# Two-layer transformer trunk: feed-forward blocks around mixed RWKV and attention

A Trainium2 kernel in Tile, and a series of changes to it. Each change is traced through the code, then its result is given.

The hidden state, 512 tokens by 1024 features, stays transposed in eight fp32 SBUF tiles while each layer runs a feed-forward block, a mix block and a second feed-forward block. Large matmuls split each operand into a high and a low part and sum three products; from pair `n_first` on, `pair_in` forms the feed-forward input products by a seven-product block scheme. The mix block steps Python generators against each other: `rwkv(q)` works on pairs of heads in 64-token chunks, `attention` on 128-token blocks, and `products` supplies large matmuls between them. PSUM is eight banks, two for each of four tags. Tile places the semaphores, and `behind` adds dependencies where small matmuls run side by side on the array.

## The inputs

The reference program's inputs, by name, type and shape:

~~~text
x: float32 [1, 512, 1024]
c: float32 [1, 1024]
w_ada: float32 [2, 1024, 9216]
b_ada: float32 [2, 9216]
g_ffn1: float32 [2, 1024]
w_ffn1_in: float32 [2, 1024, 5632]
w_ffn1_out: float32 [2, 2816, 1024]
g_mix: float32 [2, 1024]
w_mix_in: float32 [2, 1024, 2560]
w_mix_out: float32 [2, 1024, 1024]
att_q_gain: float32 [2, 64]
att_k_gain: float32 [2, 64]
att_sinks: float32 [2, 8]
rwkv_mu: float32 [2, 1024]
rwkv_w0: float32 [2, 256]
rwkv_w_w2: float32 [2, 64, 256]
rwkv_a0: float32 [2, 256]
rwkv_a_w2: float32 [2, 64, 256]
rwkv_g_w2: float32 [2, 128, 256]
rwkv_k_k: float32 [2, 256]
rwkv_k_a: float32 [2, 256]
rwkv_r_k: float32 [2, 4, 64]
rwkv_gn_w: float32 [2, 256]
rwkv_gn_b: float32 [2, 256]
conv_w: float32 [2, 3, 256]
g_ffn2: float32 [2, 1024]
w_ffn2_in: float32 [2, 1024, 5632]
w_ffn2_out: float32 [2, 2816, 1024]
~~~

## The kernel

This version passes the check below. Parts that the changes do not touch are left out, as marked.

~~~python
import math
from contextlib import ExitStack, contextmanager, nullcontext
import concourse.bass as bass
import concourse.tile as tile
from concourse import mybir
from concourse._compat import with_exitstack
F32 = mybir.dt.float32
F32R = mybir.dt.float32r
I32 = mybir.dt.int32
AF = mybir.ActivationFunctionType
ALU = mybir.AluOpType
AXL = mybir.AxisListType
ORDER = mybir.DependencyInfo(mybir.DependencyClass.Sync, mybir.DependencyReason.DATA)
P = 128
D = 1024
T = 512
L = 2
KD = D // P
FF = 2816
NF = FF // P
EPS = 1e-6
GN_EPS = 64e-5
NB = T // P
CH = 64
NC = T // CH
HB = math.exp(-0.5) / 2
BASE = 16
PAD = 26
GAP = 448
GROUPS = ((0, 12), (12, 22))
RWKV_WORK, ATT_WORK, FILL_WORK = 29.8, 15.2, 129.6
def _columns(spec):
    cols, n = {}, 0
    for name, w in spec:
        cols[name] = (n, n + w)
        n += w
    return cols, n
PAR, NPAR = _columns((
# ... lines 39 to 42 left out
CON, NCON = _columns((
    ("ident", P), ("bones", P), ("su", CH), ("iu", CH), ("diag", CH),
    ("lev0", CH), ("lev1", CH), ("i64", CH), ("mc", P), ("mp", P), ("mq", P),
))
@with_exitstack
def trunk_kernel(ctx, tc, ins, out, layers=L, phases=("ffn1", "mix", "ffn2")):
    nc = tc.nc
    PSUM = bass.MemoryType.PSUM
    const = ctx.enter_context(tc.tile_pool(name="const", bufs=1))
    small_ = ctx.enter_context(tc.tile_pool(name="small", bufs=2))
    hp_ = ctx.enter_context(tc.tile_pool(name="hres", bufs=1))
    wp = ctx.enter_context(tc.tile_pool(name="wp", bufs=3))
    hn0 = ctx.enter_context(tc.tile_pool(name="hn0", bufs=2))
    hnp = ctx.enter_context(tc.tile_pool(name="hnp", bufs=2 * KD - 2))
    hnp.tile([P, GAP // 4], F32, name="gap", tag="gap", bufs=1)
    sp = ctx.enter_context(tc.tile_pool(name="sp", bufs=2))
    ps = ctx.enter_context(tc.tile_pool(name="ps", bufs=4, space=PSUM))
    dram = ctx.enter_context(tc.tile_pool(name="dram", bufs=1, space=bass.MemoryType.DRAM))
    tt, stt, ts = nc.vector.tensor_tensor, nc.vector.scalar_tensor_tensor, nc.vector.tensor_scalar
    act, mm = nc.scalar.activation, nc.tensor.matmul
    def E(name="e", dt=F32):
        return sp.tile([P, T], dt, name=name, tag="e", bufs=4)
    BANKS = ("mm", "r0", "r1", "x")
    turn = [0]
    def psum(shape, name, tag="x"):
        return ps.tile(shape, F32, name=name, tag=tag, bufs=2)
    def psmm(tags=("mm",)):
        turn[0] += 1
        return psum([P, T], "ps_mm", tags[turn[0] % len(tags)])
    def mm3(acc, w, k, x, sl, start, stop):
        wH, wL, xH, xL = w[0][:, k], w[1][:, k], x[0][:, sl], x[1][:, sl]
        mm(acc, wH, xH, start=start, stop=False)
        mm(acc, wH, xL, start=False, stop=False)
        mm(acc, wL, xH, start=False, stop=stop)
    def mm6(acc, w, k, x, start, stop):
        for n, (a, b) in enumerate(((0, 0), (0, 1), (1, 0))):
            for sl in HALVES:
                mm(acc[:, sl], w[a][:, k], x[b][:, sl], start=start and n == 0 and sl is HALVES[0], stop=stop and n == 2, skip_group_check=True)
    def split(hi, lo, src):
        nc.scalar.copy(hi, src)
        nc.vector.tensor_sub(lo, src, hi.bitcast(F32))
    def rows_of(k, names):
        pool = hnp if k else hn0
        return tuple(pool.tile([P, T], F32R, name=n, tag="hn") for n in names)
    ALL = slice(0, T)
    HALVES = (slice(0, T // 2), slice(T // 2, T))
    rows = (slice(0, CH), slice(CH, P))
    cT = const.tile([P, KD], F32, name="cT")
    nc.sync.dma_start(cT, ins["cT"])
    con = const.tile([P, NCON], F32, name="con")
    nc.sync.dma_start(con[:, :P], ins["con"][:, :P])
    h = []
    for i in range(KD):
        t = hp_.tile([P, T], F32, name=f"h{i}")
        nc.sync.dma_start(t, ins["xT"][i])
        h.append(t)
    par = const.tile([P, L, NPAR], F32, name="par")
    nc.sync.dma_start(par, ins["par"])
    const.tile([P, PAD], F32, name="pad")
    cact = const.tile([P, KD], F32, name="cact")
    act(cact, cT, AF.Silu)
    ones_f = sp.tile([P, P], F32, name="ones_f", tag="e", bufs=4)
    nc.vector.memset(ones_f, 1.0)
    ones_r = const.tile([P, P], F32R, name="ones_r")
    nc.scalar.copy(ones_r, ones_f)
    ones = ones_r.bitcast(F32)
    zero = const.tile([P, CH], F32, name="zero")
    nc.vector.memset(zero, 0.0)
    vals = {}
    for name, v in (("eps", EPS), ("eps64", 64 * EPS), ("gneps", GN_EPS), ("nhb", -HB)):
        t = const.tile([P, 1], F32, name=f"v_{name}")
        nc.vector.memset(t, v)
        vals[name] = t
    def prm(l, name):
        a, b = PAR[name]
        return par[:, l, a:b]
    def cst(name):
        a, b = CON[name]
        return con[:, a:b]
    def rep(name, n):
        a = cst(name)
        return a.unsqueeze(1).to_broadcast([P, n, a.shape[1]])
    def rep2(name, n):
        a = cst(name)
        return a.unsqueeze(1).unsqueeze(1).to_broadcast([P, 2, n, a.shape[1]])
# ... lines 128 to 130 left out
    def ada_dot(out_, w, crep):
        stt(w, w, 1.0, crep, ALU.mult, ALU.mult, accum_out=out_)
    def ada_crep(pool):
        c = pool.tile([P, D], F32, name="crep", tag="crep", bufs=1)
        nc.sync.dma_start(c, ins["crep"])
        act(c, c, AF.Silu)
        return c
    def ada_steps(pool, crep, n, behind=None):
        cols = []
        for l, i, k in todo[:n]:
            ada_turn[0] += 1
            w = pool.tile([P, D], F32, name="wada", tag=("first", "third", "sum1")[ada_turn[0] % 3], bufs=1)
            nc.gpsimd.dma_start(w, ins["wadaT"][l, i, k])
            cols.append(w)
        with tc.issue_after(behind.ins) if behind else nullcontext():
            for m, (w, (l, i, k)) in enumerate(zip(cols, todo)):
                if (l, i) not in mod:
                    mod[l, i] = const.tile([P, KD], F32, name=f"mod{l}_{i}")
# ... lines 149 to 154 left out
    def ada_until(pool, crep, l, i):
        while todo and todo[0] <= (l, i, KD - 1):
            ada_steps(pool, crep, 1)
    def new_ss():
        return sp.tile([P, T], F32, name="ss", tag="ss")
    def add_ss(ss, i, sl=ALL):
        if ss is None:
            return
        if i == 0:
            act(ss[:, sl], h[0][:, sl], AF.Square)
        else:
            sq = square(i, sl)
            tt(ss[:, sl], ss[:, sl], sq, ALU.add)
    def square(i, sl):
        sq = E("sq")[:, sl]
        act(sq, h[i][:, sl], AF.Square)
        return sq
    def norm(l, g, ish, isc, ss):
        hn = [rows_of(k, ("hnH", "hnL")) for k in range(KD)]
        gm = small_.tile([P, KD], F32, name="gmod", tag="gmod")
        rstd = {}
        def scale(ks=slice(0, KD)):
            stt(gm[:, ks], mod[l, isc][:, ks], 1.0, prm(l, g)[:, ks], ALU.add, ALU.mult)
        def stats(sl, sqs):
            pt = psum([P, 2], "ps_ss")
            for b in range(2):
                cols = slice(b * P, (b + 1) * P)
                parts = [ss[:, sl][:, cols]] + [sq[:, cols] for sq in sqs]
                for n, x in enumerate(parts):
                    mm(pt[:, b : b + 1], x, ones[:, :1], start=n == 0, stop=n == len(parts) - 1)
            r = E("rstd")[:, :2]
            act(r, pt, AF.Sqrt, bias=vals["eps"], scale=1.0 / D)
            nc.vector.reciprocal(r, r)
            rstd[sl.start] = r
        def spread(sl):
            r, pt = rstd[sl.start], psum([P, T // 2], "ps_rstd", "r0" if sl.start else "x")
            for b in range(2):
                mm(pt[:, b * P : (b + 1) * P], r[:, b : b + 1].to_broadcast([P, P]), cst("ident"), start=True, stop=True)
            rstd[sl.start] = pt
        queue = []
        def apply(sl, ks):
            for i in ks:
                a, sh = hn[i][0][:, sl], mod[l, ish][:, i : i + 1]
                t = E("hn_t")[:, : T // 2]
                stt(t, h[i][:, sl], gm[:, i : i + 1], rstd[sl.start], ALU.mult, ALU.mult)
                queue.append((i, sl, t, sh, act(a, t, AF.Identity, bias=sh)))
                if len(queue) > 1:
                    low()
        def low():
            i, sl, t, sh, a = queue.pop(0)
            return a, stt(hn[i][1][:, sl], t, sh, hn[i][0][:, sl].bitcast(F32), ALU.add, ALU.subtract)
        return hn, scale, stats, spread, apply, low
    loads = []
    def load_w(src, n=KD, raw=None, pair=None):
        w = raw or wp.tile([P, KD, P], F32, name="wraw", tag="wraw", bufs=2)
        wH, wL = pair or (wp.tile([P, KD, P], F32R, name=x, tag=x, bufs=4) for x in ("wH", "wL"))
        loads.append(nc.sync.dma_start(w[:, :n], src))
        split(wH[:, :n], wL[:, :n], w[:, :n])
        return wH, wL
    @contextmanager
    def behind_all(marks):
        with ExitStack() as stack:
            for m in marks:
                stack.enter_context(tc.issue_after(m.ins))
            yield
    def projector(srcs, hn, tags, pts=None, ahead=0, ready=None):
        ws, marks = ready or ([], ())
        def fetch(n):
            with behind_all(marks):
                ws.extend(load_w(s) for s in srcs[len(ws) : n])
# ... lines 225 to 244 left out
    def residual(pt, i, gate, ss, sl=ALL):
        done = stt(h[i][:, sl], pt, gate[:, i : i + 1], h[i][:, sl], ALU.mult, ALU.add)
        add_ss(ss, i, sl)
        return done
    def last_residual(pt, i, gate, ss, sl):
        residual(pt, i, gate, None, sl)
        return None if ss is None else square(i, sl)
    HAND = {mybir.EngineType.DVE, mybir.EngineType.Activation}
# ... lines 253 to 255 left out
        def run(pt, seq, sl, first, at=()):
            for n, (w, k, x) in enumerate(seq):
                mm3(pt, w, k, x, sl, first and n == 0, n == len(seq) - 1)
                for m, f in at:
                    if m == n:
                        f()
        def half(i, pt, sl):
            return last_residual(pt, i, gate, ss, sl)
        def bank():
            return psmm(BANKS[1:3])[:, : T // 2]
# ... lines 266 to 290 left out
    def ffn(l, w_in, w_pair, w_out, hn, im, ss, need, then, ready, first=None):
        H2 = T // 2
        lo_, hi_ = HALVES
        with tc.tile_pool(name="act", bufs=1) as ap_:
            com = {n: tuple(ap_.tile([P, 4, H2], F32R, name=x, tag="com", bufs=8) for x in ("comH", "comL")) for n in ("P1", "P2", "T3", "T4")}
            ap_.tile([P, (512 - GAP) // 4], F32, name="gap", tag="gap")
            n_first = 2 if first is None else 4
            tiles = (t for t in projector([w_in[l, j, g] for j in range(2 * n_first) for g in range(2)], hn, BANKS[:3], first, 1, ready) if t is not None)
            xs, waiting, done, after = {}, [], [None], [None]
            def flush():
                for f in waiting:
                    done[0] = f()
                waiting.clear()
            def hl(w):
                pair = tuple(wp.tile([P, KD, P], F32R, name=x, tag=x, bufs=4) for x in ("wH", "wL"))
                split(*pair, w)
                return pair
            def raw(src, tag=None):
                w = (ap_.tile if tag else wp.tile)([P, KD, P], F32, name=tag or "wraw", tag=tag or "wraw", bufs=1 if tag else 2)
                with tc.issue_after(after[0].ins) if after[0] else nullcontext():
                    nc.sync.dma_start(w, src)
                return w
            def plus(w, src):
                nc.gpsimd.dma_start(w, src, accum_op=ALU.add)
            def new_x(p):
                X = tuple(ap_.tile([P, 2, T], F32R, name=x, tag="act", bufs=12) for x in ("actH", "actL"))
                for i in range(2):
                    xs[2 * p + i] = tuple(x[:, i] for x in X)
                return X
            rows_, sums = [], {}
            def whole(n):
                for k in (2 * n, 2 * n + 4):
                    x = ap_.tile([P, 2, T], F32, name="x", tag="act", bufs=12)
                    for i in range(2):
                        tt(x[:, i], *(t.bitcast(F32) for t in hn[k + i]), ALU.add)
                    rows_.append(x)
            def combine(name):
                tags = {"P1": "crep", "P2": "sum1", "T3": "crep"}
                if n_first == 4:
                    tags.update(P1="first", T3="first")
                q = sums["P2"] if name == "T4" else ap_.tile([P, 4, H2], F32, name="q", tag=tags[name], bufs=1)
                sums[name] = q
                for n in range(2):
                    x1, x2, y = rows_[2 * n], rows_[2 * n + 1], q[:, 2 * n : 2 * n + 2]
                    if name == "P1":
                        tt(y, x1[:, :, lo_], x1[:, :, hi_], ALU.subtract)
                    elif name == "P2":
                        stt(y, x2[:, :, hi_], -1.0, sums["P1"][:, 2 * n : 2 * n + 2], ALU.mult, ALU.subtract)
                    elif name == "T3":
                        tt(y, x2[:, :, hi_], x1[:, :, hi_], ALU.subtract)
                    else:
                        stt(y, y, -1.0, x2[:, :, lo_], ALU.mult, ALU.subtract)
                split(*com[name], q)
            P1, P2, T3, T4 = ([tuple(t[:, k] for t in com[n]) for k in range(4)] for n in ("P1", "P2", "T3", "T4"))
            B11, B21, B22 = ([tuple(t[:, sl] for t in hn[k0 + k]) for k in range(4)] for k0, sl in ((0, lo_), (4, lo_), (4, hi_)))
            def prod(pt, w, x, start):
                for i in range(2):
                    for k in range(4):
                        wH, wL = (t[:, 4 * i + k] for t in w)
                        mm(pt[:, i], wH, x[k][0], start=start and i + k == 0, stop=False, skip_group_check=True)
                        mm(pt[:, i], wH, x[k][1], start=False, stop=False, skip_group_check=True)
                        mm(pt[:, i], wL, x[k][0], start=False, stop=k == 3, skip_group_check=True)
            def put(X, sl, x):
                nc.scalar.copy(X[0][:, :, sl], x)
                return tt(X[1][:, :, sl], x, X[0][:, :, sl].bitcast(F32), ALU.subtract)
            def pair_in(p):
                A = lambda g, kh: w_pair[l, p, g, kh]
                turns = ("r0", "r1") if p % 2 else ("r1", "r0")
                pD, pF, pG = (psum([P, 2, H2], n, t) for n, t in zip(("ps_d", "ps_f", "ps_g"), ("mm",) + turns))
                X = new_x(p)
                half_ = lambda n: E(n).rearrange("p (i t) -> p i t", i=2)
                S = raw(A(1, 0), ("sum0", "sum1")[p % 2])
                plus(S, A(1, 1))
                prod(pF, hl(S), P1, True)
                up = half_("up")
                nc.scalar.copy(up, pF)
                a11 = raw(A(0, 0), "first")
                prod(pD, hl(a11), B11, True)
                s1 = half_("s1")
                nc.scalar.copy(s1, pD)
                tt(S, S, a11, ALU.add)
                flush()
                prod(pD, hl(S), P2, False)
                s2 = half_("s2")
                nc.scalar.copy(s2, pD)
                a12 = raw(A(0, 1))
                prod(pG, hl(a12), B21, True)
                gate = half_("gate")
                tt(gate, pG, s1, ALU.add)
                act(gate, gate, AF.Silu)
                tt(S, S, a12, ALU.add)
                S3 = raw(A(0, 0), "third")
                plus(S3, A(1, 0))
                prod(pD, hl(S3), T3, False)
                tt(up, pD, up, ALU.add)
                prod(pF, hl(S), B22, False)
                tt(s2, pF, s2, ALU.add)
                act(s2, s2, AF.Silu)
                tt(up, s2, up, ALU.mult)
                put(X, hi_, up)
                def rest():
                    prod(pD, hl(raw(A(1, 1))), T4, False)
                    tt(gate, pD, gate, ALU.mult)
                    return put(X, lo_, gate)
                waiting.append(rest)
            turn_ = [0]
            def pieces(i, j0, j1, spare=False):
                n = (j1 - j0) // 2
                for k0 in (j0, j0 + n):
                    turn_[0] += spare
                    w = ap_.tile([P, KD, P], F32, name="wraw", tag="sum0", bufs=1) if spare and turn_[0] % 3 == 0 else None
                    yield k0, n, load_w(w_out[l, i, :, k0 : k0 + n], n, w)
            when = {8 * (n_first == 4) + m: n for m, n in ((1, 0), (3, 1), (4, "P1"), (5, "P2"), (6, "T3"), (7, "T4"))}
            beside = lambda m: m in when and (combine if type(when[m]) is str else whole)(when[m])
            crep = ada_crep(ap_) if n_first == 4 else None
            for g, (j0, j1) in enumerate(GROUPS):
                for p in range(j0 // 2, j1 // 2):
                    if p < n_first:
                        X = new_x(p)
                        for j in (2 * p, 2 * p + 1):
# ... lines 411 to 415 left out
                            stt(s, s, -1.0, pu, ALU.mult, ALU.mult)
                            nc.scalar.copy(xs[j][0], s)
                            behind = tt(xs[j][1], s, xs[j][0].bitcast(F32), ALU.subtract)
                            beside(2 * j + 1)
                            if n_first == 4:
# ... lines 421 to 431 left out
                if g == 0:
                    cg = small_.tile([P, KD], F32, name="cg", tag="cg")
# ... lines 434 to 450 left out
            raws = [ap_.tile([P, KD, P], F32, name="wraw", tag="com", bufs=8) for _ in range(8)]
            seqs, own = [], (("sum1", "sum0"), ("third", "first"))
            for i in (KD - 2, KD - 1):
                seq = []
                for m in range(2):
                    pair = None if i < KD - 1 else tuple(ap_.tile([P, KD, P], F32R, name=x, tag=t, bufs=1) for x, t in zip(("wH", "wL"), own[m]))
# ... lines 457 to 465 left out
    def mix(l, hn, ss, mp, then, ready):
        wi, wo1, wo2 = ins["wmi"], ins["wmo1"], ins["wmo2"]
        def small(name, w, bufs=2):
            return mp.tile([P, w], F32, name=name, tag=name, bufs=bufs)
        def pair(name):
            return rows_of(name != "y4", (name + "H", name + "L"))
        def S(q, name, shape=(P, T)):
            return mp.tile(list(shape), F32, name=f"{name}{q}", tag=f"s{q}", bufs=8)
        def U(q, name, shape):
            return mp.tile(shape, F32, name=f"{name}{q}", tag=f"u{q}", bufs=4)
        def EQ(q, name):
            return mp.tile([P, T], F32, name=name, tag=f"e{q}", bufs=2)
        def EA(name):
            return mp.tile([P, T], F32, name=name, tag="ea", bufs=3)
        def A(name):
            return mp.tile([P, T], F32, name=name, tag="att", bufs=2)
        def headsum(src, name, tag="x"):
            pt = psum([P, T], name, tag)
            mm(pt, cst("bones"), src, start=True, stop=True)
            return pt
        def behind(m, other):
            if other is not None:
                tc.add_manual_dep(m.ins, other.ins.name, ORDER, reason="neighbours on the array run together")
        chunks = lambda t: t.rearrange("p (c t) -> p c t", t=CH)
        blocks = lambda t: t.rearrange("p (b c) -> p b c", c=P)
        lw = mp.tile([P, 2 * P], F32, name="lw", tag="lw")
        nc.sync.dma_start(lw, ins["lora"][l])
        mu, cwp = prm(l, "mu"), prm(l, "cw")
        cm = small_.tile([P, KD], F32, name="cm", tag="cg")
# ... lines 495 to 498 left out
        def shifted(pt, j, z):
            act(z, pt, AF.Copy, scale=got["om"][:, j : j + 1])
            stt(z[:, 1:], pt[:, : T - 1], mu[:, j : j + 1], z[:, 1:], ALU.mult, ALU.add)
            return z
        def products():
            tiles = projector([wi[l, n] for n in range(20)], hn, ("mm",), ready=ready)
            def tile_():
                pt = None
                while pt is None:
                    pt = next(tiles)
                    if pt is None:
                        yield
                return pt
# ... lines 512 to 534 left out
            V = blocks(A("V"))
            nc.scalar.copy(V, pv)
            qr = mp.tile([P, 4, T], F32, name="qr", tag="qr")
# ... lines 538 to 566 left out
            gd = shifted((yield from tile_()), 7, mp.tile([P, T], F32, name="gd", tag="gd"))
# ... lines 568 to 571 left out
            for q in range(2):
# ... lines 573 to 578 left out
                cv = mp.tile([P, T], F32, name="conv_y", tag="cv", bufs=1) if q == 0 else EA("conv_y")
# ... lines 580 to 602 left out
            for i in (6, 7):
                hl = tuple(mp.tile([P, KD, P], F32R, name=x, tag="u0", bufs=4) for x in ("wH", "wL"))
# ... lines 605 to 611 left out
        def rwkv(q):
            R = f"r{q}"
# ... lines 614 to 655 left out
            AR = U(q, "AR", [P, 2, NC, CH])
            tt(AR[:, 0, :, 1:], chunks(Pt)[:, :, : CH - 1], chunks(kk)[:, :, 1:], ALU.mult)
            nc.vector.tensor_copy(AR[:, 0, :, 0], chunks(kk)[:, :, 0])
            be = a_
            tt(be, kk, a_, ALU.mult)
            tt(be, be, iP, ALU.mult)
            tt(AR[:, 1], chunks(r_[q]), chunks(Pt), ALU.mult)
            ka = iP
            tt(ka, k2, iP, ALU.mult)
            other = tt(bo, pb, v_[q], ALU.mult)
            def pairs(src, name, other):
                M = U(q, name, [P, 2, NB, 2, CH])
                pts = [psum([P, NB, 2, CH], "ps_c", R) for _ in range(2)]
                with tc.manual_schedule(engines={mybir.EngineType.PE}):
                    for b in range(NB):
                        for e in range(2):
                            for c in range(2):
                                n = 2 * b + c
                                m = mm(pts[e][rows[c], b], src[rows[e], n * CH : (n + 1) * CH], AR[rows[e], :, n], start=True, stop=True)
                                behind(m, other)
                msk = con[:, CON["su"][0] : CON["iu"][1]].unsqueeze(1).to_broadcast([P, NB, 2 * CH])
                for e in range(2):
                    other = tt(M[:, e].rearrange("p b a t -> p b (a t)"), pts[e].rearrange("p b a t -> p b (a t)"), msk, ALU.mult)
                yield 1.4
                return M, other
            B_, other = yield from pairs(be, "B", other)
            LT = B_[:, :, :, 0]
            dl = dram.tile([P, 2 * NB, CH], F32, name="dl", tag=f"dl{q}", bufs=2)
            nc.sync.dma_start(dl, LT.rearrange("p e b t -> p (e b) t"))
            NM = CH // BASE
            NT = 2 * NM * 2 * NB
            square = lambda t: t[:NT, : BASE * BASE].rearrange("p (t u) -> p t u", u=BASE)
            G = square(EQ(q, "G"))
            for c in range(2):
                for m in range(NM):
                    n = (c * NM + m) * 2 * NB
                    p0 = c * CH + m * BASE
                    src = dl[p0 : p0 + BASE, :, m * BASE : (m + 1) * BASE]
                    nc.sync.dma_start(G[n : n + 2 * NB], src.rearrange("r n t -> n r t"))
            V_ = square(EQ(q, "inv"))
            nc.gpsimd.memset(V_, 0.0)
            nc.gpsimd.memset(V_.rearrange("p t u -> p (t u)")[:, :: BASE + 1], 1.0)
            for s in range(BASE - 1):
                n = BASE - 1 - s
                t = mp.tile([NT, BASE * BASE // 4], F32, name="elim", tag=f"el{q}")[:, : n * (s + 1)].rearrange("p (t u) -> p t u", u=s + 1)
                tt(t, G[:, s, s + 1 :].unsqueeze(2).to_broadcast([NT, n, s + 1]), V_[:, s : s + 1, : s + 1].to_broadcast([NT, n, s + 1]), ALU.mult)
                tt(V_[:, s + 1 :, : s + 1], V_[:, s + 1 :, : s + 1], t, ALU.subtract)
            di = dram.tile([2 * NM, 2 * NB, BASE, BASE], F32, name="di", tag=f"di{q}", bufs=2)
            nc.sync.dma_start(di.rearrange("m n t u -> (m n) t u"), V_)
            C_ = EQ(q, "C")[:, : 2 * NB * BASE].rearrange("p (n u) -> p n u", u=BASE)
            for m in range(2 * NM):
                nc.sync.dma_start(C_[m * BASE : (m + 1) * BASE], di[m].rearrange("n t u -> t n u"))
            AX = U(q, "AX", [P, 2, NB, 2, CH])
            def tmajor(src, name):
                pt = psum([P, NB, P], name, R)
                for b in range(NB):
                    nc.tensor.transpose(pt[:, b], src[:, b * P : (b + 1) * P], cst("ident"))
                return pt
            def tcopy(src, name):
                t = blocks(S(q, name))
                nc.scalar.copy(t, tmajor(src, "ps_" + name))
                return t
            def alphas():
                pt = tmajor(AR[:, 0].rearrange("p c t -> p (c t)"), "ps_ta")
                for e in range(2):
                    nc.scalar.copy(AX[:, e, :, 0], pt[:, :, rows[e]])
            K_, other = yield from pairs(ka, "K", other)
            pt = tmajor(v_[q], "ps_vN").rearrange("p b (e d) -> p (b e) d", e=2)
            mv = small(f"mv{q}", 2 * NB)
            nc.vector.tensor_reduce(mv, pt, AXL.X, ALU.add)
            vN = S(q, "vN")
            stt(vN.rearrange("p (b d) -> p b d", d=CH), mv.unsqueeze(2).to_broadcast([P, 2 * NB, CH]), -1.0 / CH, pt, ALU.mult, ALU.add)
            vN = blocks(vN)
            yield 0.4
            px = psum([P, 2, NB, CH], "ps_xv", R)
            for e in range(2):
                for b in range(NB):
                    for c in range(2):
                        mm(px[rows[c], e, b], K_[rows[c], e, b, 0], vN[rows[c], b, rows[e]], start=True, stop=True)
            nc.scalar.copy(AX[:, :, :, 1], px)
            yield 1.3
            alphas()
            yield 0.4
            beN = tcopy(be, "beN")
            yield 0.4
            kaN = tcopy(ka, "kaN")
            yield 0.4
            T_ = S(q, "T", (P, 2, NB, CH))
            TT = S(q, "TT", (P, 2, NB, CH))
            T4 = T_.rearrange("p e b (m u) -> p (e b) m u", u=BASE)
            msk = cst("diag").rearrange("p (m u) -> p m u", u=BASE).unsqueeze(1).to_broadcast([P, 2 * NB, NM, BASE])
            tt(T4, C_.unsqueeze(2).to_broadcast([P, 2 * NB, NM, BASE]), msk, ALU.mult)
            nc.vector.transpose(TT.rearrange("p e b t -> p (e b t)"), T_.rearrange("p e b t -> p (e b t)"))
            X = S(q, "X", (P, 2, NB, CH))
            def each(name, lhs, rhs):
                pt = psum([P, 2, NB, CH], name, R)
                for e in range(2):
                    for b in range(NB):
                        for c in range(2):
                            mm(pt[rows[c], e, b], lhs[rows[c], e, b], rhs[rows[c], e, b], start=True, stop=True)
                return pt
            for lev in range(2):
                px = each("ps_x", LT, T_)
                tt(X, px, rep2(f"lev{lev}", NB), ALU.mult)
                yield 1.3
                if lev == 0:
                    p1 = each("ps_t", TT, X)
                    tt(T_, T_, p1, ALU.subtract)
                    yield 1.3
                p2 = each("ps_tt", X, TT)
                tt(TT, TT, p2, ALU.subtract)
                yield 1.3
            Wn = AX.rearrange("p e b a t -> p e b (a t)")
            for e in range(2):
                pt = psum([P, NB, P], "ps_w2", R)
                for b in range(NB):
                    for c in range(2):
                        mm(pt[rows[c], b], TT[rows[c], e, b], Wn[rows[c], e, b], start=True, stop=True)
                other = nc.scalar.mul(Wn[:, e], pt, -1.0)
                yield 1.1
            GT = chunks(S(q, "GT"))
            N = chunks(S(q, "N"))
            pgs = [psum([P, 2, NB, CH], "ps_gn", R) for _ in range(2)]
            ce = [(c, e) for c in range(2) for e in range(2)]
            with tc.manual_schedule(engines={mybir.EngineType.PE}):
                for b in range(NB):
                    for c, e in ce:
                        m = mm(pgs[c][rows[e], 0, b], Wn[rows[c], e, b, :CH], beN[rows[c], b, rows[e]], start=True, stop=True)
                        behind(m, other)
                    for c, e in ce:
                        mm(pgs[c][rows[e], 1, b], kaN[rows[c], b, rows[e]], vN[rows[c], b, rows[e]], start=True, stop=False)
                    for c, e in ce:
                        mm(pgs[c][rows[e], 1, b], beN[rows[c], b, rows[e]], Wn[rows[c], e, b, CH:], start=False, stop=True)
            for c, pg in enumerate(pgs):
                tt(GT[:, c::2], pg[:, 0], rep("i64", NB), ALU.add)
                other = tt(N[:, c::2], pg[:, 1], pc[:, c::2].unsqueeze(2).to_broadcast([P, NB, CH]), ALU.mult)
            yield 2.2
            St = S(q, "St", (P, NC, CH))
            nc.vector.tensor_copy(St[:, 1], N[:, 0])
            RT = S(q, "RT")
            y = S(q, "y")
            pos = [psum([P, 2, NB, CH], "ps_o", R) for _ in range(2)]
            with tc.manual_schedule(engines={mybir.EngineType.PE}):
                for b in range(NB):
                    for c, e in ce:
                        m = mm(pos[c][rows[e], 0, b], Wn[rows[c], e, b, :CH], B_[rows[c], e, b, 1], start=True, stop=True)
                        behind(m, other)
                    for c, e in ce:
                        mm(pos[c][rows[e], 1, b], Wn[rows[c], e, b, CH:], B_[rows[c], e, b, 1], start=True, stop=False)
                    for c, e in ce:
                        mm(pos[c][rows[e], 1, b], vN[rows[c], b, rows[e]], K_[rows[c], e, b, 1], start=False, stop=True)
            for c, po in enumerate(pos):
                tt(chunks(RT)[:, c::2], po[:, 0], AR[:, 1, c::2], ALU.add)
                nc.scalar.copy(chunks(y)[:, c::2], po[:, 1])
            yield 2.2
            for c in range(1, NC - 1):
                pt = psum([P, CH], "ps_s", R)
                for e in range(2):
                    mm(pt[rows[e]], GT[rows[e], c], St[rows[e], c], start=True, stop=True)
                stt(St[:, c + 1], pt, pc[:, c : c + 1], N[:, c], ALU.mult, ALU.add)
                yield 0.6
            pt = psum([P, NC, CH], "ps_ys", R)
            for c in range(1, NC):
                for e in range(2):
# ... lines 820 to 831 left out
            if q == 0:
                got["gw"] = mp.tile([P, 2 * P], F32, name="gw", tag="lw")
# ... lines 834 to 839 left out
        def attention():
            kt, V, qr, rq = got["kt"], got["V"], got["qr"], got["rq"]
            snk = prm(l, "sinks").rearrange("p (i g) -> p g i", g=2)
            def scores(b):
                qs = slice(b * P, (b + 1) * P)
                both = [mp.tile([P, 4, P], F32, name="Sc", tag="Sc", bufs=2) for _ in range(2)]
                if b == 0:
                    for Sc in both:
                        nc.gpsimd.memset(Sc, -1e30)
                for i0 in (0, 2):
                    pts = [psum([P, 2, 2, P], "ps_sc") for _ in range(2)]
                    with tc.manual_schedule(engines={mybir.EngineType.PE}):
                        for i in range(2):
                            for g, pt in enumerate(pts):
                                if b:
                                    m = mm(pt[:, i].rearrange("p a c -> p (a c)"), qr[rows[g], i0 + i, qs], kt[rows[g], (b - 1) * P : (b + 1) * P], start=True, stop=True)
                                else:
                                    m = mm(pt[:, i, 1], qr[rows[g], i0 + i, qs], kt[rows[g], qs], start=True, stop=True)
                                behind(m, free[0])
                    for Sc, pt in zip(both, pts):
                        if b:
                            nc.scalar.copy(Sc[:, i0 : i0 + 2], pt[:, :, 0])
                        free[0] = nc.vector.copy_predicated(Sc[:, i0 : i0 + 2], rep("mq", 2).bitcast(I32), pt[:, :, 1])
                    yield 1.0
                for g, Sc in enumerate(both):
                    softmax(b, g, Sc)
                return both
            def softmax(b, g, Sc):
                rqb = rq.rearrange("p (b i g) -> p b g i", i=4, g=2)[:, b, g]
                mx = small("mx", 4)
                nc.vector.tensor_reduce(mx, Sc, AXL.X, ALU.max)
                tt(mx, mx, rqb, ALU.mult)
                tt(mx, mx, snk[:, g], ALU.max)
# ... lines 873 to 877 left out
                for i in range(4):
                    act(Sc[:, i], Sc[:, i], AF.Exp, bias=mx[:, i : i + 1], scale=rqb[:, i : i + 1], accum_out=den[:, i : i + 1])
                tt(den, den, es, ALU.add)
                nc.vector.reciprocal(den, den)
                tt(Sc, Sc, den.unsqueeze(2).to_broadcast([P, 4, P]), ALU.mult)
            made, free = [None], [None]
            def turned(b, Sc):
                pt = psum([P, 4, P], "ps_pt")
                for i in range(4):
                    nc.tensor.transpose(pt[:, i], Sc[:, i], cst("ident"))
                both = []
                for name, src in (("mc", b), ("mp", b - 1))[: 1 + (b > 0)]:
                    t = E("p" + name)
                    made[0] = tt(t.rearrange("p (i q) -> p i q", q=P), pt, rep(name, 4), ALU.mult)
                    both.append((t, src))
                return both
            for b in range(NB):
                qs = slice(b * P, (b + 1) * P)
                pm = []
                for Sc in (yield from scores(b)):
                    pm.append(turned(b, Sc))
                    yield 0.4
                po = psum([P, 4, P], "ps_av")
                for n in range(len(pm[0])):
                    for g in range(2):
                        t, src = pm[g][n]
                        m = mm(po[rows[g]].rearrange("p i q -> p (i q)"), V[:, src, rows[g]], t, start=n == 0, stop=n == len(pm[0]) - 1)
                        behind(m, made[0])
                free[0] = nc.scalar.copy(qr[:, :, qs], po)
                yield 1.0
            done.add("ya")
        prod = products()
        live, waiting = {}, {"rwkv0": lambda: rwkv(0), "rwkv1": lambda: rwkv(1), "att": attention}
        left, fill, credit = 2 * RWKV_WORK + ATT_WORK, FILL_WORK, 0.0
        more = True
        def product_step():
            nonlocal fill, credit, more
            step = next(prod, "end")
            more = step != "end"
            if step is None:
                credit -= 0.65
                fill -= 0.65
            else:
                credit = min(credit, 0.0)
        while more or live:
            for n in [n for n in waiting if n in done]:
                live[n] = waiting.pop(n)()
            if more and not live:
                product_step()
            for n in list(live):
                cost = next(live[n], None)
                if cost is None:
                    del live[n]
                else:
                    credit += cost * max(fill, 0.0) / max(left, 1.0)
                    left -= cost
                while credit > 0 and more:
                    product_step()
        xr = []
        for q in range(2):
            x = pair("yr")
            split(*x, yr[q])
            xr.append(x)
        steps = then()
        raws = mp.tile([P, 2, KD, P], F32, name="wraw", tag="qr")
# ... lines 943 to 956 left out
    def normed(n, ss):
        l, p = seq[n]
        g, im = what[p]
        return norm(l, g, im, im + 1, ss)
    def begin(pool):
# ... lines 962 to 964 left out
        col = {n: pool.tile([P, KD], F32, name=n, tag=n) for n in ("sc", "sh", "gb", "gm0", "sh0")}
        stt(col["gb"], bsc, 1.0, g1, ALU.add, ALU.mult)
        wa, wf, ws = {}, [], []
        def fetch(m):
            for n in (0, 2):
                w = pool.tile([P, 2, D], F32, name="wada", tag="wada", bufs=8)
                nc.sync.dma_start(w, ins["wa0"][m, :, n : n + 2])
                wa[m, n], wa[m, n + 1] = w[:, 0], w[:, 1]
        def fetch_w():
            j, g = divmod(len(wf), 2)
            w = pool.tile([P, KD, P], F32, name="wfirst", tag="wfirst", bufs=4)
            nc.sync.dma_start(w, ins["w1i"][0, j, g])
            wf.append(w)
        def split_w(n):
            pair = tuple(wp.tile([P, KD, P], F32R, name=x, tag=x, bufs=4) for x in ("wH", "wL"))
            split(*pair, wf[n])
            ws.append(pair)
        def scales(m):
            for n in range(2):
                k = slice(2 * m + n, 2 * m + n + 1)
                ada_dot(col["sc"][:, k], wa[m, n], crep)
                stt(col["gm0"][:, k], col["sc"][:, k], g1[:, k], col["gb"][:, k], ALU.mult, ALU.add)
        def shifts(m):
            k0, k1 = (slice(2 * m + n, 2 * m + n + 1) for n in range(2))
            ada_dot(col["sh"][:, k0], wa[m, 2], crep)
            tt(col["sh0"][:, k0], col["sh"][:, k0], bsh[:, k0], ALU.add)
            pt = psum([P, 1], "ps_ada")
            for k in range(KD):
                mm(pt, wa[m, 3][:, k * P : (k + 1) * P], cact[:, k : k + 1], start=k == 0, stop=k == KD - 1)
            tt(col["sh0"][:, k1], pt, bsh[:, k1], ALU.add)
        def normed(k):
            z = E("z")
            tt(z, h[k], rstd, ALU.mult)
            x = E("hn_t")
            act(x, z, AF.Identity, bias=col["sh0"][:, k : k + 1], scale=col["gm0"][:, k : k + 1])
            split(*hn[k], x)
        pw = psum([P, T], "ps_warm", "r1")
        wide = ones_r.unsqueeze(1).to_broadcast([P, 4, P])
        def warm(n):
            for _ in range(n):
                mm(pw.rearrange("p (a b) -> p a b", b=P), ones_r, wide, start=True, stop=True)
        warm(3)
        crep = pool.tile([P, D], F32, name="crep", tag="crep")
# ... lines 1008 to 1029 left out
        r = pool.tile([P, NB], F32, name="rstd_t", tag="rstd_t")
# ... lines 1031 to 1061 left out
    with tc.tile_pool(name="first", bufs=1) as fp:
        hn, first = begin(fp)
    ready = None
    for n, (l, p) in enumerate(seq):
# ... lines 1066 to 1068 left out
        def then():
            if nss is None:
                return [lambda *_: None] * 5
            nhn, scale, *steps = normed(n + 1, nss)
            nxt.append(nhn)
            scale()
            l2, p2 = seq[n + 1]
            if p2 == "mix":
                srcs = [ins["wmi"][l2, k] for k in range(4)]
            else:
                srcs = [ins["w1i" if p2 == "ffn1" else "w2i"][l2, *divmod(k, 2)] for k in range(4)]
            return steps + [lambda k, raw: ws.append(load_w(srcs[k], KD, raw))]
        if p == "mix":
            with tc.tile_pool(name="mix", bufs=1) as mp:
# ... lines 1083 to 1121 left out
    def cols(v, n):
        return v.reshape(L, n, P).transpose(2, 0, 1)
    def twice(v):
        return np.concatenate([v, v], axis=1).T[:, :, None]
# ... lines 1126 to 1135 left out
    def lower(k, u, v):
        return (u >> (k + 1) == v >> (k + 1)) & ((u >> k) & 1 == 1) & ((v >> k) & 1 == 0)
# ... lines 1138 to 1142 left out
def kernel(**inputs):
    import numpy as np
    import concourse.bacc as bacc
    from concourse.bass_utils import run_bass_kernel_spmd
    arrays = {"in_" + k: v for k, v in lay_out({k: np.asarray(v) for k, v in inputs.items()}).items()}
    nc = bacc.Bacc("TRN2", target_bir_lowering=False, num_devices=1)
    ins = {k[3:]: nc.dram_tensor(k, v.shape, mybir.dt.from_np(v.dtype), kind="ExternalInput").ap() for k, v in arrays.items()}
    out = nc.dram_tensor("out", (KD, P, T), F32, kind="ExternalOutput").ap()
    with tile.TileContext(nc) as tc:
        trunk_kernel(tc, ins, out)
    res = run_bass_kernel_spmd(nc, [arrays], core_ids=[0])
    return np.ascontiguousarray(res.results[0]["out"].reshape(D, T).T)[None]
~~~

## The check

Each version is built for the chip and then run in the instruction-level simulator with its race detector on. The run must end, and the outputs must be finite and agree with the reference within bounds. A version can fail by a data race (a PSUM bank conflict among them), a semaphore race, a deadlock, NaN or inf, wrong values, a read of memory that it has not written, or a refusal by the build. The simulator fills memory that was never written with NaN and refuses most reads of bytes that still belong to an earlier tile. Tile gives a tile its slot at its first write; tiles of one tag take their slots in the order in which the code first writes them, while other ready work may be reordered; a deadlock over slots is found when the kernel is built.

## Change 1, to the kernel above

~~~diff
--- before.py
+++ after.py
@@ -343,13 +343,14 @@
                 split(*com[name], q)
             P1, P2, T3, T4 = ([tuple(t[:, k] for t in com[n]) for k in range(4)] for n in ("P1", "P2", "T3", "T4"))
             B11, B21, B22 = ([tuple(t[:, sl] for t in hn[k0 + k]) for k in range(4)] for k0, sl in ((0, lo_), (4, lo_), (4, hi_)))
-            def prod(pt, w, x, start):
-                for i in range(2):
+            def prod(pt, w, x, start, parts=(0, 1)):
+                for i in parts:
                     for k in range(4):
                         wH, wL = (t[:, 4 * i + k] for t in w)
                         mm(pt[:, i], wH, x[k][0], start=start and i + k == 0, stop=False, skip_group_check=True)
                         mm(pt[:, i], wH, x[k][1], start=False, stop=False, skip_group_check=True)
-                        mm(pt[:, i], wL, x[k][0], start=False, stop=k == 3, skip_group_check=True)
+                        last = mm(pt[:, i], wL, x[k][0], start=False, stop=k == 3, skip_group_check=True)
+                return last
             def put(X, sl, x):
                 nc.scalar.copy(X[0][:, :, sl], x)
                 return tt(X[1][:, :, sl], x, X[0][:, :, sl].bitcast(F32), ALU.subtract)
@@ -367,14 +368,26 @@
                 a11 = raw(A(0, 0), "first")
                 prod(pD, hl(a11), B11, True)
                 s1 = half_("s1")
-                nc.scalar.copy(s1, pD)
+                copied = nc.scalar.copy(s1, pD)
                 tt(S, S, a11, ALU.add)
+                alone = p == n_first == 2
+                if alone:
+                    a12 = raw(A(0, 1))
+                    right = hl(a12)
+                    front = prod(pG, right, B21, True, (0,))
                 flush()
-                prod(pD, hl(S), P2, False)
+                with tc.issue_after(copied.ins) if alone else nullcontext():
+                    second = hl(S)
+                with tc.issue_after(front.ins) if alone else nullcontext():
+                    middle = prod(pD, second, P2, False)
                 s2 = half_("s2")
                 nc.scalar.copy(s2, pD)
-                a12 = raw(A(0, 1))
-                prod(pG, hl(a12), B21, True)
+                if alone:
+                    with tc.issue_after(middle.ins):
+                        back = prod(pG, right, B21, False, (1,))
+                else:
+                    a12 = raw(A(0, 1))
+                    back = prod(pG, hl(a12), B21, True)
                 gate = half_("gate")
                 tt(gate, pG, s1, ALU.add)
                 act(gate, gate, AF.Silu)
@@ -383,7 +396,8 @@
                 plus(S3, A(1, 0))
                 prod(pD, hl(S3), T3, False)
                 tt(up, pD, up, ALU.add)
-                prod(pF, hl(S), B22, False)
+                with tc.issue_after(back.ins) if alone else nullcontext():
+                    prod(pF, hl(S), B22, False)
                 tt(s2, pF, s2, ALU.add)
                 act(s2, s2, AF.Silu)
                 tt(up, s2, up, ALU.mult)
~~~

For the `pair_in` call with `p == n_first == 2`, the change loads `a12` earlier, splits the `pG` product in two around the `P2` product, and adds ordering edges. Two things are to be checked: whether the second half of `pG`, begun with `start=False`, overwrites rather than adds to old PSUM contents, and whether the `issue_after` edges and the `wraw`, `wH` and `wL` slots leave an order that can complete.

`pG` has shape `[P, 2, H2]`: 2 × 256 fp32, exactly one 2 KiB bank. `front` covers `i = 0`, and only its matmul with `i + k == 0` starts a group. That matmul clears the written-bits of the whole bank, and `front` then sets bits only in columns 0–255. Between `front` and `back` come `flush()` and `middle`. As printed, this is the first `pair_in` call of the block, so no earlier `rest` waits in `flush()`; `middle` writes `pD` of tag `"mm"`, in another bank than `pG` of tag `"r0"`. The Trainium skill's PSUM page says that a matmul without the start flag overwrites where the bit is clear. So the first of `back`'s 12 matmuls overwrites columns 256–511 and the other 11 add.

Each `issue_after` names an instruction traced earlier: `copied`, `front`, `middle`, `back`. The edges therefore only point backwards, and `front` needs just `right`, `B21` and the `"r0"` bank of `pG`, whose earlier holders are traced before it. `a12` holds one of two `wraw` slots until `tt(S, S, a12)`; this call's next untagged `raw` is in its own `rest`, which runs after that. `right` and `second` are the third and fourth of four `wH`/`wL` pairs. The fifth and sixth reuse the pairs of the `P1` and `B11` products, traced before `front`. No grant waits on later work.

Verdict: it passes the check.

Result: the version passed the check.

## Change 2, to the kernel above

~~~diff
--- before.py
+++ after.py
@@ -785,7 +785,7 @@
                     for c, e in ce:
                         mm(pgs[c][rows[e], 1, b], kaN[rows[c], b, rows[e]], vN[rows[c], b, rows[e]], start=True, stop=False)
                     for c, e in ce:
-                        mm(pgs[c][rows[e], 1, b], beN[rows[c], b, rows[e]], Wn[rows[c], e, b, CH:], start=False, stop=True)
+                        mm(pgs[c][rows[e], 1, b], beN[rows[c], b, rows[e]], Wn[rows[c], c ^ e, b, CH:], start=False, stop=True)
             for c, pg in enumerate(pgs):
                 tt(GT[:, c::2], pg[:, 0], rep("i64", NB), ALU.add)
                 other = tt(N[:, c::2], pg[:, 1], pc[:, c::2].unsqueeze(2).to_broadcast([P, NB, CH]), ALU.mult)
@@ -798,10 +798,10 @@
             with tc.manual_schedule(engines={mybir.EngineType.PE}):
                 for b in range(NB):
                     for c, e in ce:
-                        m = mm(pos[c][rows[e], 0, b], Wn[rows[c], e, b, :CH], B_[rows[c], e, b, 1], start=True, stop=True)
+                        m = mm(pos[c][rows[e], 0, b], Wn[rows[c], c ^ e, b, :CH], B_[rows[c], e, b, 1], start=True, stop=True)
                         behind(m, other)
                     for c, e in ce:
-                        mm(pos[c][rows[e], 1, b], Wn[rows[c], e, b, CH:], B_[rows[c], e, b, 1], start=True, stop=False)
+                        mm(pos[c][rows[e], 1, b], Wn[rows[c], c ^ e, b, CH:], B_[rows[c], e, b, 1], start=True, stop=False)
                     for c, e in ce:
                         mm(pos[c][rows[e], 1, b], vN[rows[c], b, rows[e]], K_[rows[c], e, b, 1], start=False, stop=True)
             for c, po in enumerate(pos):
~~~

The change indexes `Wn` by `c ^ e` instead of `e` in the second `N` product and in both `pos` products that read it. Two things are to be checked: whether `Wn[rows[c], c ^ e, b]` as written holds head `e` of chunk `c`, and whether these three products and the untouched `GT` product take the same head from `Wn` for each `pgs` and `pos` block.

`alphas()` copies `pt[:, :, rows[e]]` into `AX[:, e, :, 0]`; in `pt` the partitions `rows[c]` are chunk 2b + c and the columns `rows[e]` are head e. `px[rows[c], e, b]` fills the other half from `K_[rows[c], e, b, 0]` and `vN[rows[c], b, rows[e]]`. The `ps_w2` loop keeps these indices and writes back to `Wn[:, e]`. The second index of `Wn` is thus the head on both partition halves. `c ^ e` equals e for c = 0 but 1 − e for c = 1, so `Wn[rows[1], c ^ e, b]` is the other head.

The `GT` product still reads `Wn[rows[c], e, b, :CH]`, head e. In `pgs[1][rows[e], 1, b]`, the `kaN` and `vN` product of head e now receives `beN` of head e times `Wn` of head 1 − e. Both `pos[1]` products multiply `Wn` of head 1 − e by `B_[rows[1], e, b, 1]` of head e. All operands lie on `rows[1]` and are 64 by 64, so nothing refuses them. `N`, `RT` and `y` are wrong in chunks 1, 3, 5 and 7, and `St[:, 2]`, built from `N[:, 1]`, carries the error onward.

Verdict: it gives wrong values.

Result: the version gave wrong values.

~~~text
output 0 (1, 512, 1024): relative error 3.450e-01 (under 2e-2 is asked for); farthest at (0, 252, 396): -6.986819267272949 for -2.309363842010498
~~~

## Change 3, to the kernel above

~~~diff
--- before.py
+++ after.py
@@ -780,7 +780,7 @@
             with tc.manual_schedule(engines={mybir.EngineType.PE}):
                 for b in range(NB):
                     for c, e in ce:
-                        m = mm(pgs[c][rows[e], 0, b], Wn[rows[c], e, b, :CH], beN[rows[c], b, rows[e]], start=True, stop=True)
+                        m = mm(pgs[c][rows[e], 0, b], Wn[rows[c], c ^ e, b, :CH], beN[rows[c], b, rows[e]], start=True, stop=True)
                         behind(m, other)
                     for c, e in ce:
                         mm(pgs[c][rows[e], 1, b], kaN[rows[c], b, rows[e]], vN[rows[c], b, rows[e]], start=True, stop=False)
~~~

The change indexes `Wn` by `c ^ e` instead of `e` in the product that fills `pgs[c][rows[e], 0, b]`. Two things are to be checked: whether `Wn[rows[c], c ^ e, b, :CH]` holds the same head as `beN[rows[c], b, rows[e]]`, and whether the resulting `GT[rows[e], c]` belongs to the same head as the `N` and `St` it meets in the `ps_s` steps.

`tcopy(be, "beN")` transposes each 128-token block, so `beN[rows[c], b, rows[e]]` is chunk 2b + c, head e. In `Wn` the head is the second index: `alphas()` copies `pt[:, :, rows[e]]` into `AX[:, e, :, 0]`, and the `ps_w2` loop multiplies `TT[rows[c], e, b]` by `Wn[rows[c], e, b]` and stores the result in `Wn[:, e]`. For c = 0, `c ^ e` is e. For c = 1 it is 1 − e: head 1 of `Wn` meets head 0 of `beN`, and the reverse. Both operands start on `rows[1]` and are 64 by 64, so the build accepts the matmul.

`pgs[1][:, 0]` goes into `GT[:, c::2]`, that is chunks 1, 3, 5 and 7. The `N` products keep index e, and `St[:, 1]` is `N[:, 0]`, so both hold head e on `rows[e]`. The `ps_s` steps run c = 1 to 6. Already at c = 1, `mm(pt[rows[e]], GT[rows[e], c], St[rows[e], c], start=True, stop=True)` applies a transition mixed from two heads to the state of one. `St[:, 2]` is wrong, and every later state is computed from it, with new mixing at c = 3 and 5.

Verdict: it gives wrong values.

Result: the version gave wrong values.

~~~text
output 0 (1, 512, 1024): relative error 1.962e-01 (under 2e-2 is asked for); farthest at (0, 257, 778): 3.88642954826355 for 0.3241221010684967
~~~

## Change 4, on top of change 1

~~~diff
--- before.py
+++ after.py
@@ -28,7 +28,7 @@
 PAD = 26
 GAP = 448
 GROUPS = ((0, 12), (12, 22))
-RWKV_WORK, ATT_WORK, FILL_WORK = 29.8, 15.2, 129.6
+RWKV_WORK, ATT_WORK, FILL_WORK = 30.5, 15.2, 129.6
 def _columns(spec):
     cols, n = {}, 0
     for name, w in spec:
@@ -414,7 +414,8 @@
                     turn_[0] += spare
                     w = ap_.tile([P, KD, P], F32, name="wraw", tag="sum0", bufs=1) if spare and turn_[0] % 3 == 0 else None
                     yield k0, n, load_w(w_out[l, i, :, k0 : k0 + n], n, w)
-            when = {8 * (n_first == 4) + m: n for m, n in ((1, 0), (3, 1), (4, "P1"), (5, "P2"), (6, "T3"), (7, "T4"))}
+            turns_ = (9, 11, 12, 13, 14, 15) if n_first == 4 else (0, 1, 2, 3, 4, 5)
+            when = dict(zip(turns_, (0, 1, "P1", "P2", "T3", "T4")))
             beside = lambda m: m in when and (combine if type(when[m]) is str else whole)(when[m])
             crep = ada_crep(ap_) if n_first == 4 else None
             for g, (j0, j1) in enumerate(GROUPS):
@@ -729,10 +730,19 @@
                 t = blocks(S(q, name))
                 nc.scalar.copy(t, tmajor(src, "ps_" + name))
                 return t
-            def alphas():
-                pt = tmajor(AR[:, 0].rearrange("p c t -> p (c t)"), "ps_ta")
-                for e in range(2):
-                    nc.scalar.copy(AX[:, e, :, 0], pt[:, :, rows[e]])
+            def quads(name, one):
+                pt = psum([P, 2, NB, CH], name, R)
+                with tc.manual_schedule(engines={mybir.EngineType.PE}):
+                    for b in range(NB):
+                        for e in range(2):
+                            for c in range(2):
+                                one(pt, e, b, c)
+                return pt
+            def turn(dst, src, name, k=lambda e, c: rows[c]):
+                def one(pt, e, b, c):
+                    r = k(e, c)
+                    mm(pt[rows[c ^ e], e, b], src(r, e, b, c), cst("ident")[r, r], start=True, stop=True)
+                nc.scalar.copy(dst, quads(name, one))
             K_, other = yield from pairs(ka, "K", other)
             pt = tmajor(v_[q], "ps_vN").rearrange("p b (e d) -> p (b e) d", e=2)
             mv = small(f"mv{q}", 2 * NB)
@@ -741,14 +751,10 @@
             stt(vN.rearrange("p (b d) -> p b d", d=CH), mv.unsqueeze(2).to_broadcast([P, 2 * NB, CH]), -1.0 / CH, pt, ALU.mult, ALU.add)
             vN = blocks(vN)
             yield 0.4
-            px = psum([P, 2, NB, CH], "ps_xv", R)
-            for e in range(2):
-                for b in range(NB):
-                    for c in range(2):
-                        mm(px[rows[c], e, b], K_[rows[c], e, b, 0], vN[rows[c], b, rows[e]], start=True, stop=True)
+            px = quads("ps_xv", lambda pt, e, b, c: mm(pt[rows[c ^ e], e, b], K_[rows[c], e, b, 0], vN[rows[c], b, rows[e]], start=True, stop=True))
             nc.scalar.copy(AX[:, :, :, 1], px)
             yield 1.3
-            alphas()
+            turn(AX[:, :, :, 0], lambda r, e, b, c: AR[r, 0, 2 * b + c], "ps_ta", lambda e, c: rows[e])
             yield 0.4
             beN = tcopy(be, "beN")
             yield 0.4
@@ -759,34 +765,35 @@
             T4 = T_.rearrange("p e b (m u) -> p (e b) m u", u=BASE)
             msk = cst("diag").rearrange("p (m u) -> p m u", u=BASE).unsqueeze(1).to_broadcast([P, 2 * NB, NM, BASE])
             tt(T4, C_.unsqueeze(2).to_broadcast([P, 2 * NB, NM, BASE]), msk, ALU.mult)
-            nc.vector.transpose(TT.rearrange("p e b t -> p (e b t)"), T_.rearrange("p e b t -> p (e b t)"))
+            flip = lambda: turn(TT, lambda r, e, b, c: T_[r, e, b], "ps_T")
+            flip()
+            yield 1.0
             X = S(q, "X", (P, 2, NB, CH))
-            def each(name, lhs, rhs):
-                pt = psum([P, 2, NB, CH], name, R)
-                for e in range(2):
-                    for b in range(NB):
-                        for c in range(2):
-                            mm(pt[rows[c], e, b], lhs[rows[c], e, b], rhs[rows[c], e, b], start=True, stop=True)
-                return pt
             for lev in range(2):
-                px = each("ps_x", LT, T_)
+                px = quads("ps_x", lambda pt, e, b, c: mm(pt[rows[c ^ e], e, b], LT[rows[c], e, b], T_[rows[c], e, b], start=True, stop=True))
                 tt(X, px, rep2(f"lev{lev}", NB), ALU.mult)
                 yield 1.3
                 if lev == 0:
-                    p1 = each("ps_t", TT, X)
+                    p1 = quads("ps_t", lambda pt, e, b, c: mm(pt[rows[c], e, b], TT[rows[c ^ e], e, b], X[rows[c ^ e], e, b], start=True, stop=True))
                     tt(T_, T_, p1, ALU.subtract)
                     yield 1.3
-                p2 = each("ps_tt", X, TT)
-                tt(TT, TT, p2, ALU.subtract)
-                yield 1.3
+                    flip()
+                    yield 1.0
+                else:
+                    p2 = quads("ps_tt", lambda pt, e, b, c: mm(pt[rows[c], e, b], X[rows[c], e, b], TT[rows[c], e, b], start=True, stop=True))
+                    tt(TT, TT, p2, ALU.subtract)
+                    yield 1.3
             Wn = AX.rearrange("p e b a t -> p e b (a t)")
+            pts = [psum([P, NB, P], "ps_w2", R) for _ in range(2)]
+            with tc.manual_schedule(engines={mybir.EngineType.PE}):
+                for b in range(NB):
+                    for e in range(2):
+                        for c in range(2):
+                            r = rows[c ^ e]
+                            mm(pts[e][rows[c], b], TT[r, e, b], Wn[r, e, b], start=True, stop=True)
             for e in range(2):
-                pt = psum([P, NB, P], "ps_w2", R)
-                for b in range(NB):
-                    for c in range(2):
-                        mm(pt[rows[c], b], TT[rows[c], e, b], Wn[rows[c], e, b], start=True, stop=True)
-                other = nc.scalar.mul(Wn[:, e], pt, -1.0)
-                yield 1.1
+                other = nc.scalar.mul(Wn[:, e], pts[e], -1.0)
+            yield 2.2
             GT = chunks(S(q, "GT"))
             N = chunks(S(q, "N"))
             pgs = [psum([P, 2, NB, CH], "ps_gn", R) for _ in range(2)]
~~~

The change moves `TT`, `X` and `AX` to partition half `c ^ e`, transposes on TensorE, reschedules `whole` and `combine` through `turns_`, and retunes `RWKV_WORK`. Two things are to be checked: whether every product pairs operands of one chunk and head across `LT`, `T_`, `X`, `TT` and `Wn`, and whether the `act`, `com`, `crep` and `sum1` slots can be granted in the new write order.

`K_[rows[c], e, b, 0]` and `vN[rows[c], b, rows[e]]` share chunk and head and go to half `c ^ e`. `LT` and `T_` meet at `rows[c]`; `TT` and `X` meet at half `c ^ e`, as do `TT` and `Wn` under `r = rows[c ^ e]`. The pairing holds.

With `n_first == 4` the steps equal the old 9, 11 to 15. With 2, the same sequence comes earlier: 4 + 4 of 12 `act` tiles, 8 of 8 `com`, `crep` passing from P1 to T3 after P2's read, `sum1` shared by P2 and T4. Slots hold.

`quads` allocates one bank: 2 × 4 × 64 = 512 fp32. For `"ps_xv"` at b = 0, (e, c) = (0, 1) reads `rows[1]` and writes `pt[rows[1], 0, 0]`. Next, (1, 0) reads `rows[0]` and writes `pt[rows[1], 1, 0]`. Those are different row tiles in the same bank and quadrants, and `one` calls no `behind`. The PSUM page says such tiles may not access one bank at once and that software must synchronise them. `"ps_ta"`, `"ps_T"`, `"ps_x"` and `"ps_t"` cross likewise, but follow in tag `R`. This pair of writes races.

Verdict: it fails with a data race.

Result: the version failed with a data race.

~~~text
PsumBankConflict: PSUM bank conflict (core 0): PE WRITE(ps_xv_5243) and the earlier PE WRITE(ps_xv_5243) both use PSUM bank 4, partitions 64-95, and nothing orders them: the earlier instruction is PE instruction #3396 and engine PE is only synchronized with PE instructions through #3365. PSUM collision: two Tensor Engine matmuls from different row tiles (stationary operands at SBUF partitions 64 and 0, tiling mode 64x64) write the same PSUM bank quadrant (partitions 64-127 and 64-127) without ordering. The PE array runs different row tiles of one tiling mode concurrently; on trn2 this is NRT error 1004 (PSUM_COLLISION) at 4 or more fp32 columns per matmul and silently wrong sums at 1-2 columns. Order the two with a semaphore wait, or put them on different banks. (neuron-cc's scheduler fences such pairs, in a pass concourse does not run; Tile serializes the accesses to each PSUM bank.)
[cut]
~~~

## Change 5, to the kernel above

~~~diff
--- before.py
+++ after.py
@@ -400,7 +400,8 @@
                     turn_[0] += spare
                     w = ap_.tile([P, KD, P], F32, name="wraw", tag="sum0", bufs=1) if spare and turn_[0] % 3 == 0 else None
                     yield k0, n, load_w(w_out[l, i, :, k0 : k0 + n], n, w)
-            when = {8 * (n_first == 4) + m: n for m, n in ((1, 0), (3, 1), (4, "P1"), (5, "P2"), (6, "T3"), (7, "T4"))}
+            turns_ = (9, 11, 12, 13, 14, 15) if n_first == 4 else (0, 1, 2, 3, 4, 5)
+            when = dict(zip(turns_, (0, 1, "P1", "P2", "T3", "T4")))
             beside = lambda m: m in when and (combine if type(when[m]) is str else whole)(when[m])
             crep = ada_crep(ap_) if n_first == 4 else None
             for g, (j0, j1) in enumerate(GROUPS):
@@ -681,7 +682,9 @@
             B_, other = yield from pairs(be, "B", other)
             LT = B_[:, :, :, 0]
             dl = dram.tile([P, 2 * NB, CH], F32, name="dl", tag=f"dl{q}", bufs=2)
-            nc.sync.dma_start(dl, LT.rearrange("p e b t -> p (e b) t"))
+            nc.sync.dma_start(dl[rows[0]], LT[rows[0]].rearrange("p e b t -> p (e b) t"))
+            for e in range(2):
+                nc.sync.dma_start(dl[rows[1], (1 - e) * NB : (2 - e) * NB], LT[rows[1], e])
             NM = CH // BASE
             NT = 2 * NM * 2 * NB
             square = lambda t: t[:NT, : BASE * BASE].rearrange("p (t u) -> p t u", u=BASE)
~~~

The change writes the lower half of `dl` with its two head blocks exchanged, and runs `whole` and `combine` at the steps listed in `turns_`. Two things are to be checked: whether `T_[rows[c], e, b]`, built from `dl` through `C_`, belongs to the same head as `LT[rows[c], e, b]`, and whether the `act`, `com`, `crep` and `sum1` slots can be granted in the new write order.

`LT` is `B_[:, :, :, 0]`, and `pairs` fills `M[:, e]` from `src[rows[e]]`, so `LT[rows[c], e, b]` is head e. The new store puts `LT[rows[1], e]` into blocks `(1 - e) * NB` to `(2 - e) * NB` of `dl`. The loads into `G`, the elimination in `V_`, the store to `di` and the loads into `C_` keep the order of the 2 × 4 blocks. `T4` multiplies `C_` by the mask with block (e b) unchanged. Hence `T_[rows[1], e, b]` holds the 16 by 16 inverses of head 1 − e. `each("ps_x", LT, T_)` multiplies them with `LT` of head e, and `TT`, transposed from `T_`, is applied to `Wn[rows[1], e, b]` of head e. All shapes fit, so nothing refuses; `Wn` is wrong in every odd chunk.

With `n_first == 4` the listed steps are the old ones. With 2, the six calls keep their sequence: 4 `act` tiles from `new_x` and 4 from `whole` out of 12, 8 of 8 `com`, `crep` free for T3 after P2 has read P1's sum, and one `sum1` tile for P2 and T4. The slots can be granted; the values are wrong.

Verdict: it gives wrong values.

Result: the version gave wrong values.

~~~text
output 0 (1, 512, 1024): relative error 9.662e-02 (under 2e-2 is asked for); farthest at (0, 213, 371): 2.620134115219116 for 0.12458798289299011
~~~
